# A change to a kernel

A Trainium2 kernel in raw Bass. Each change is traced through the code before it is run; then its result is given, and at the end why.

## The inputs

From the reference program:

~~~python
D_MODEL = 1024
BATCH = 1
SEQ = 256
DEPTH = 1
EPS = 1e-6
ROPE_THETA = 500000.0
ROPE_FRACTION = 4
ROT_HEAD_DIM = 64
ROPE_DIM = ROT_HEAD_DIM // ROPE_FRACTION
Q_BLOCK = 128
MAX_POS_OFFSET = 2048
DA_HEADS = 4
DA_QK_DIM = 64
DA_V_DIM = 2 * DA_QK_DIM
DA_WIDTH = DA_HEADS * DA_V_DIM
DS_HEADS = 8
DS_KV_HEADS = 2
DS_HEAD_DIM = 64
DS_WIDTH = DS_HEADS * DS_HEAD_DIM
IDX_HEADS = 8
IDX_DIM = 64
TOPK_MAX = 256
MEM_TOKENS = 256
MEM_HEADS = 4
MEM_HEAD_DIM = 128
MEM_WIDTH = MEM_HEADS * MEM_HEAD_DIM
PEER_HEADS = 8
PEER_N_KEYS = 128
PEER_N_EXPERTS = PEER_N_KEYS * PEER_N_KEYS
PEER_QUERY_DIM = 128
PEER_HALF = PEER_QUERY_DIM // 2
PEER_TOPK = 16
PEER_CHUNK = 128
DA_Q_COLS = DA_HEADS * 2 * DA_QK_DIM
DA_K_COLS = DA_HEADS * 2 * DA_QK_DIM
DA_V_COLS = DA_WIDTH
DS_Q_COLS = DS_WIDTH
DS_K_COLS = DS_KV_HEADS * DS_HEAD_DIM
DS_V_COLS = DS_KV_HEADS * DS_HEAD_DIM
IX_Q_COLS = IDX_HEADS * IDX_DIM
IX_K_COLS = IDX_DIM
IX_W_COLS = IDX_HEADS
GATE_COLS = 2 * D_MODEL
def setup_inputs(seed=0):
    out = dict(first_inputs(seed))
    for name, value in second_inputs(seed + 1).items():
        if name != "x":
            out[name + "_2"] = value
    return out
def setup_inputs(seed=0):
    import zlib
    import numpy as np
    out = dict(_drawn_inputs(seed))
    spreads = {}
    factors = {'da_subln_g': 3.205,
     'gate_bias': 5.436,
     'norm_mem_g': 8.0,
     'mem_kv_norm_g': 6.952,
     'norm_ffn_g': 2.803,
     'ffn_conv_b_2': 8.0,
     'ple_gate_norm_2': 5.828,
     'rw_a0_2': 4.268,
     'rw_k_k_2': 3.586,
     'rw_k_a_2': 2.727,
     'rw_ln_w_2': 3.106,
     'rw_ln_b_2': 8.0,
     'mla_q_norm_2': 8.0,
     'mla_kv_norm_2': 4.988}
    for name, (base, spread) in spreads.items():
        noise = np.random.default_rng([zlib.crc32(name.encode()), seed]).standard_normal(out[name].shape)
        drawn = base * np.exp(spread * noise) if base else spread * noise
        out[name] = __import__('jax').numpy.asarray(drawn.astype(out[name].dtype))
    for name, factor in factors.items():
        out[name] = (out[name] * factor).astype(out[name].dtype)
    return out
~~~

## The kernel

This version passes the check below. Parts that the changes do not touch are left out, as marked.

~~~python
import math
from contextlib import ExitStack, contextmanager
import numpy as np
import concourse.bass as bass
from concourse import mybir
F32 = mybir.dt.float32
I32 = mybir.dt.int32
U32 = mybir.dt.uint32
F32R = mybir.dt.float32r
BF16 = mybir.dt.bfloat16
ALU = mybir.AluOpType
ACT = mybir.ActivationFunctionType
AX = mybir.AxisListType.X
P = 128
T = 256
TT = T // P
D = 1024
DC = D // P
# ... lines 19 to 23 left out
RING = 4
# ... lines 25 to 28 left out
POSITIONS_AT = 65 * T
# ... lines 30 to 32 left out
L = 64
# ... lines 34 to 51 left out
PARAM_AT = {}
# ... lines 53 to 59 left out
CONST_AT = {c: i for i, c in enumerate(CONSTS)}
# ... lines 61 to 90 left out
N_GROUPS = _g
# ... lines 92 to 95 left out
        self.make, self.made, self.base, self.total = make, None, 0, 0
    @property
    def sem(self):
        self.made = self.made or self.make()
        return self.made
    def up(self, by=1):
        self.total += by
        return self.sem
    def at(self, n):
        return self.base + n
class Normed:
    def __init__(self, source, gain, chunks=DC, size=D, ready=(), keys=()):
        self.source, self.gain, self.chunks, self.size = source, gain, chunks, size
        self.ready, self.keys = ready, keys
# ... lines 110 to 115 left out
        self.place, self.rows = place, rows
# ... lines 117 to 120 left out
        self.source, self.sem, self.value, self.keys = source, sem, value, ()
# ... lines 122 to 125 left out
        self.source, self.ready, self.keys = source, ready, keys
# ... lines 127 to 131 left out
        self.ready, self.join, self.clear = ready, join, clear
class Times:
    def __init__(self, place, factor, first, onto=None):
        self.place, self.factor, self.first, self.onto = place, factor, first, onto
class Applied:
    def __init__(self, place, by, gain, to):
        self.place, self.by, self.gain, self.to = place, by, gain, to
# ... lines 139 to 143 left out
        self.at, self.until, self.banks, self.late = None, None, (), 0
# ... lines 145 to 164 left out
        self.place, self.tiles, self.rot = place, tiles, rot
# ... lines 166 to 170 left out
        self.place, self.gate, self.conv, self.taps, self.bias = place, gate, conv, taps, bias
class Unit:
    def __init__(self, mode, at, slot, place, chunks, tile, count, block, source):
        self.mode, self.at, self.slot, self.place, self.chunks = mode, at, slot, place, chunks
        self.tile, self.count, self.block, self.source = tile, count, block, source
        self.end = (block + chunks * count) // HALF
class Kernel:
    def __init__(self, nc, ctx, dram, out):
# ... lines 179 to 182 left out
        self.hn = sb("hn", [P, DC, T])
# ... lines 184 to 191 left out
        self.bank = [ctx.enter_context(nc.psum_tensor(f"bank{i}", [P, 512], F32)) for i in range(8)]
# ... lines 193 to 195 left out
        self.used = ctx.enter_context(nc.semaphore("weights_used"))
        self.sent = 0
        self.split = 0
        self.taken = 0
# ... lines 200 to 203 left out
        self.fetched = Counter(
            lambda: ctx.enter_context(nc.semaphore("fetched")))
# ... lines 206 to 222 left out
    def counter(self, name):
        if name not in self.counters:
            self.counters[name] = Counter(
                lambda: self.ctx.enter_context(self.nc.semaphore(name)))
        s = self.counters[name]
        s.base = s.total
        return s
    def chain(self, eng, name):
        if name not in self.chains:
            self.chains[name] = Counter(
                lambda: self.ctx.enter_context(self.nc.semaphore(f"{name}_chain")))
        c = self.chains[name]
        def link(ins):
            ins.then_inc(c.up(), 1)
            eng.wait_ge(c.sem, c.total)
        return link
    def param(self, name, chunk=0):
        at = PARAM_AT[name] + chunk
        return self.params[:, at:at + 1]
    def const(self, name):
        return self.consts[:, CONST_AT[name], :]
    def at(self, first, chunks, width=T):
        return self.arena[:, first:first + chunks * width].rearrange("p (c t) -> p c t", c=chunks)
# ... lines 246 to 255 left out
    def send(self, sp, g, at, source, it=0, turn=0):
# ... lines 257 to 269 left out
        to = self.ring[:, at, :].rearrange("p (k m f) -> p k m f", k=k, f=P)
# ... lines 271 to 275 left out
        lo = (q - tile) * k if chunks == DC else 0
# ... lines 277 to 282 left out
        end = min(split // 2 + RING, N_GROUPS)
# ... lines 284 to 304 left out
        at = slice((n % HALF) * P, (n % HALF + 1) * P)
# ... lines 306 to 310 left out
        at = slice((n % HALF) * P, (n % HALF + count) * P)
# ... lines 312 to 314 left out
        self.nc.tensor.matmul(to, lh, rh, start=start, stop=False, **more)
        self.nc.tensor.matmul(to, lh, rl, start=False, stop=False, **more)
        return self.nc.tensor.matmul(to, ll, rh, start=False, stop=stop, **more)
# ... lines 318 to 352 left out
        taken = self.taken
        for name, mode, source, place in jobs:
# ... lines 355 to 365 left out
        self.taken = taken
# ... lines 367 to 385 left out
        squared = [self.hn if s is not also else self.at(0, DC) for s, _, _ in norms]
# ... lines 387 to 389 left out
        summed = [self.bank[6 if s is also or i and beside is not None else 7][:, 0:T]
                  for i, (s, _, _) in enumerate(norms)]
# ... lines 392 to 413 left out
        rows = sorted({normed(u) for u, unit in enumerate(units)
                       if unit.mode == "tm" and normed(u) is not None})
# ... lines 416 to 429 left out
        def end(u, h):
            unit = units[u]
            tiles = unit.count if unit.mode == "tm" else min(unit.count, 2 * h + 2)
            return -(-(unit.block + unit.chunks * tiles) // HALF)
# ... lines 434 to 478 left out
        for source, at, chunks, start, _, slot in sources:
# ... lines 480 to 488 left out
        for i, (_, start, u) in enumerate(norms):
# ... lines 490 to 680 left out
                            nc.tensor.matmul(self.bank[6][:, 0:T], self.const("ones"),
                                             norm.squares[:, c, :], start=c == 0,
                                             stop=c == left - 1)
                        for c in range(left):
                            ins = nc.tensor.matmul(summed[i], self.const("ones"),
                                                   squared[i][:, c, :], start=c == 0,
                                                   stop=c == left - 1)
                        ins.then_inc(sums.up(), 1)
        state = {"kept": False, "inputs": 0, "folds": 0, "act": None, "dve": None}
# ... lines 690 to 926 left out
        bank = [b[:, :].rearrange("p (c t) -> p c t", c=2) for b in banks]
        gate, conv = gated.gate[:, u % 2, :, :], gated.conv[:, u % 2, :, :]
        each = inverse.unsqueeze(1).broadcast_to([P, 2, T])
# ... lines 930 to 950 left out
        source, to = half
# ... lines 952 to 954 left out
    def norm(self, source, gain, to, chunks=DC, size=D, eps=EPS, tokens=T):
# ... lines 956 to 975 left out
                    nc.tensor.matmul(ps, self.const("ones"), sq[:, c % 2, 0:tokens], start=c == 0,
                                     stop=c == chunks - 1).then_inc(sums.up(), 1)
# ... lines 978 to 990 left out
        tables = self.at(at, 2)
        self.sin, self.cos = tables[:, 0, :], tables[:, 1, :]
        loaded, gains, first_landed, soon_landed, kept = (
            self.counter(s) for s in ("loaded", "gains_landed", "ones_landed", "soon_landed",
                                     "positions_kept"))
        got, spread, angles, sines, dots, weights, exps = (
            self.counter(s) for s in ("positions_float", "positions_spread", "angles", "sines_made",
                                     "short_sums", "values_spread", "exps_made"))
# ... lines 999 to 1013 left out
        ones = CONST_AT["ones"]
# ... lines 1015 to 1034 left out
            nc.tensor.matmul(self.bank[7][:, 0:T], self.consts[0:1, CONST_AT["ones"], :], row,
                             start=True, stop=True).then_inc(spread.up(), 1)
            pe.wait_ge(dots.sem, dots.at(1))
            nc.tensor.matmul(self.bank[6][:, 0:2], self.consts[0:1, CONST_AT["ones"], :],
                             dot[:, 0:2], start=True, stop=True).then_inc(weights.up(), 1)
# ... lines 1040 to 1100 left out
        loaded, got, spread, kept, folded, angles = (
            self.counter(s) for s in ("positions_loaded", "positions_float", "positions_spread",
                                     "positions_kept", "angles_folded", "angles"))
# ... lines 1104 to 1110 left out
        def spread_positions(pe, bank):
            pe.wait_ge(got.sem, got.at(1))
            nc.tensor.matmul(bank, self.consts[0:1, CONST_AT["ones"], :], row, start=True, stop=True)\
                .then_inc(spread.up(), 1)
# ... lines 1115 to 1149 left out
    def attention_steps(self, tag, groups, work, kept, stat, places, fill=None, lam=None):
        nc = self.nc
        scored, scaled, expd, turned, held, mixed, normed, faced, done = (
            self.counter(f"{tag}_{s}") for s in ("dense_scored", "scaled", "dense_expd", "dense_probs_turned",
                                                 "probs_kept", "dense_mixed_values", "heads_normed",
                                                 "heads_turned", "ds_attention_out"))
# ... lines 1156 to 1185 left out
            def mix(f):
                _, _, keys, _, _, values, bank, col = flat[f]
                pe.wait_ge(held.sem, held.at(f + 1))
                if f in starts and starts.index(f) >= apart:
                    pe.wait_ge(normed.sem, normed.at(starts.index(f) - apart + 1))
                dv = values[0].shape[1]
                for j in range(keys // P):
                    ins = nc.tensor.matmul(self.bank[bank][:, col:col + dv],
                                           pt[f % 2][:, j * P:(j + 1) * P], values[j],
                                           start=j == 0, stop=j == keys // P - 1)
                ins.then_inc(mixed.up(), 1)
# ... lines 1197 to 1484 left out
    def memory(self, kmem, vm, *segments):
        x = self.x
        q, out = self.at(12 * T, 4), self.at(16 * T, 4)
        work = self.at(24 * T, 8)
# ... lines 1489 to 1507 left out
    def peer_scores(self):
        nc = self.nc
        x, hn = self.x, self.hn
# ... lines 1511 to 1514 left out
        scored = self.counter("dense_scored")
# ... lines 1516 to 1539 left out
    def expert_scores(self, sc, at):
        nc = self.nc
        hn = self.hn
# ... lines 1543 to 1545 left out
        shifted, expd, weighed, spun = (self.counter(s) for s in
                                        ("shifted", "dense_expd", "weights_made", "dense_probs_turned"))
        side, turned, number, one, less = self.choice_views()
# ... lines 1549 to 1557 left out
        with nc.Block(no_gpsimd_drain=True) as block:
# ... lines 1559 to 1622 left out
            def _(dve):
# ... lines 1624 to 1628 left out
                made = self.choose_experts(dve, sc, at, chosen)
# ... lines 1630 to 1655 left out
    def choose_experts(self, dve, sc, at, chosen):
# ... lines 1657 to 1664 left out
        made = [0]
# ... lines 1666 to 1668 left out
        def best(four, some, of):
# ... lines 1670 to 1675 left out
            for rest in (0, 8):
                part = slice(rest, rest + 8)
# ... lines 1678 to 1743 left out
    def expert_weights(self, hot):
        nc = self.nc
        turned, number, one, less = self.choice_views()[1:]
# ... lines 1747 to 1752 left out
        each = step * batch
# ... lines 1754 to 1756 left out
        with nc.Block(no_gpsimd_drain=True) as block:
            @block.scalar
            def _(act):
                def subtract(it, b):
# ... lines 1761 to 1792 left out
            def _(dve):
# ... lines 1794 to 1811 left out
                def merge(it, b):
                    dve.wait_ge(crossed.sem, it * step + crossed.at(b + 1))
                    part = scores[:, :, bass.ds(it * each + b * batch, batch)]
# ... lines 1815 to 1877 left out
    def expert_sum(self, s_high, s_low):
# ... lines 1879 to 1887 left out
        with nc.Block(no_gpsimd_drain=True) as block:
# ... lines 1889 to 1936 left out
            def _(dve):
# ... lines 1938 to 1955 left out
                for b in range(DC // 2):
                    part = self.x[:, 2 * b:2 * b + 2, :]
# ... lines 1958 to 1984 left out
    def mla(self, segments):
        nc = self.nc
        x, hn = self.x, self.hn
# ... lines 1988 to 1990 left out
        work = self.at(54 * T, 8)
# ... lines 1992 to 2000 left out
        turned = Roped(lambda n, c: q[:, n:n + c, :], 16, self.const("rot_2"), scaled[:, 0, :],
# ... lines 2002 to 2021 left out
    def key_rope_steps(self, one, keys, cos, sin, part, bank):
# ... lines 2023 to 2045 left out
        def act_steps(act):
            for i in range(count):
                if i in (2, 4):
                    act.wait_ge(roped.sem, roped.at(1))
                    some = keys[64:96, 4 * i - 8:4 * i - 4, :]
# ... lines 2051 to 2054 left out
    def hybrid(self):
        nc = self.nc
        x, hn = self.x, self.hn
        free = [0]
        def place(chunks, width=T):
            at = free[0]
            free[0] += chunks * width
            assert free[0] <= HYBRID_ROOM - 2 * T
            return self.at(at, chunks, width)
        out, rw = place(8), place(15)
# ... lines 2065 to 2073 stand in the diff
        mixing = self.mixing_steps(rw, mixed, keep, bent)
        mixing.at, mixing.until, mixing.banks = "hyb_fm", "lora", (0, 1, 2, 3, 4, 5)
        self.products([("hyb_rw", "fm", h, lambda n, c: rw[:, n:n + c, :]),
                       ("hyb_fm", "fm", h, lambda n, c: qk[:, n:n + c, :]),
                       ("hyb_v", "tm", h, lambda h, n, c: v[:, h, n * P:(n + c) * P]),
                       ("lora", "fm", Held(mixed[:, 12:13, :], bent.sem, bent.at(1)),
                        lambda n, c: lora[:, n:n + c, :]),
# ... lines 2081 to 2096 stand in the diff
        ready, faded, done = (self.counter(s) for s in ("output_ready", "tokens_faded", "tokens_mixed"))
        order = [12, 13, 14] + list(range(12))
# ... lines 2099 to 2103 left out
        def act_steps(act):
            for i in range(count):
                if i == 0:
                    act.wait_ge(ready.sem, ready.at(1))
# ... lines 2108 to 2119 left out
        def dve_steps(dve):
            for i in range(count):
                if i == 0:
                    nc.vector.tensor_scalar(keep[:, 0:15], mu, -1.0, 1.0, ALU.mult, ALU.add)\
                        .then_inc(ready.up(), 1)
                if 0 <= i - 1 < len(order):
                    c = order[i - 1]
                    dve.wait_ge(faded.sem, faded.at(i))
                    nc.vector.scalar_tensor_tensor(
                        out=mixed[:, c, 1:T], in0=rw[:, c, 0:T - 1], scalar=mu[:, c:c + 1],
# ... lines 2130 to 2136 stand in the diff
        H = 8
        C = math.exp(-0.5)
        r_, k_, v_ = mixed[:, 0:4, :], mixed[:, 4:8, :], mixed[:, 8:12, :]
        sw, a = lora[:, 0:4, :], lora[:, 4:8, :]
        cum, kk, reset, grow = spare[:, 0:4, :], spare[:, 4:8, :], spare[:, 8, :], spare[:, 9:13, :]
# ... lines 2142 to 2155 stand in the diff
                def score(h):
                    r, c = 64 * (h % 2), h // 2
                    if h >= 4:
                        pe.wait_ge(soft.sem, soft.at(h - 3))
# ... lines 2160 to 2164 left out
                    nc.tensor.matmul(bank[:, P:T], k[r:r + 64, c, 0:P], q[r:r + 64, c, P:T],
                                     start=True, stop=True)
# ... lines 2167 to 2197 stand in the diff
                self.token_sums(pe, bt, 7).then_inc(ready.up(), 1)
                for t in range(TT):
# ... lines 2200 to 2203 left out
                    ins.then_inc(turned.up(), 1)
                for h in range(4, H):
                    score(h)
                pe.wait_ge(rooted.sem, rooted.at(1))
# ... lines 2208 to 2223 stand in the diff
                    nc.scalar.activation(sw[:, c, :], sw[:, c, :], ACT.Sigmoid,
                                         bias=self.param("rw_w0_2", c)).then_inc(opened.up(), 1)
                for c in range(4):
                    nc.scalar.activation(a[:, c, :], a[:, c, :], ACT.Sigmoid,
                                         bias=self.param("rw_a0_2", c)).then_inc(opened.up(), 1)
                for h in range(H):
                    act.wait_ge(scored.sem, scored.at(h + 1))
                    bank = self.bank[h % 4][:, 0:W]
                    nc.scalar.activation(z_(h), bank, ACT.Copy, scale=64 ** -0.5).then_inc(zs.up(), 1)
                    nc.scalar.activation(l_(h), bank, ACT.Abs, scale=64 ** -0.5).then_inc(soft.up(), 1)
                    if h == 3:
                        act.wait_ge(turned.sem, turned.at(1))
                        nc.scalar.activation(v_tm[:, 0, :], self.bank[5][:, :], ACT.Copy)\
                            .then_inc(kept_act.up(), 1)
                        act.wait_ge(shrunk.sem, shrunk.at(1))
                        self.wide_root(size, by_head).then_inc(rooted.up(), 1)
                        act.wait_ge(decay.sem, decay.at(1))
                        nc.scalar.activation(grow, cum, ACT.Exp, scale=C)
                        nc.scalar.activation(at, at, ACT.Exp, scale=-C).then_inc(decays.up(), 1)
                act.wait_ge(spread.sem, spread.at(1))
                nc.scalar.activation(rt, cum, ACT.Exp, scale=-C).then_inc(decays.up(), 1)
# ... lines 2245 to 2272 stand in the diff
                nc.vector.scalar_tensor_tensor(out=centre, in0=self.const("head_ones"),
                                               scalar=-1.0 / 64, in1=self.const("ident"),
                                               op0=ALU.mult, op1=ALU.add)
                dve.wait_ge(raised.sem, raised.at(4))
                nc.vector.tensor_tensor(bt, kk, kk, ALU.mult).then_inc(squared.up(), 1)
                link(nc.vector.memset(reset, 1.0))
                link(nc.vector.memset(reset.rearrange("p (n l) -> p n l", l=L)[:, :, 0:1], 0.0))
                dve.wait_ge(opened.sem, opened.at(4))
                for c in range(4):
# ... lines 2282 to 2284 left out
                    ins.then_inc(raised.up(), 1)
# ... lines 2286 to 2303 left out
                ins.then_inc(squared.up(), 1)
                dve.wait_ge(spread.sem, spread.at(1))
                for s, bank in self.banks(5):
                    ins = nc.vector.tensor_tensor(kk[:, s, :], kk[:, s, :], bank, ALU.mult)
                ins.then_inc(used.up(), 1)
                dve.wait_ge(used.sem, used.at(1))
                link(nc.vector.tensor_tensor(bt, kk, a, ALU.mult))
                dve.wait_ge(decays.sem, decays.at(1))
                link(nc.vector.tensor_tensor(bt, bt, grow, ALU.mult))
                link(nc.vector.tensor_tensor(kt, k_, grow, ALU.mult))
                link(nc.vector.scalar_tensor_tensor(
# ... lines 2315 to 2335 stand in the diff
        return flat.rearrange("p (h d) -> p h d", d=64), flat.rearrange("p (t f) -> p t f", t=TT)
    def token_sums(self, pe, source, bank):
# ... lines 2338 to 2345 left out
    def over_heads(self, pe, values, bank):
        for c in range(4):
            for t in range(TT):
                each = values[:, t, c * P:(c + 1) * P]
# ... lines 2350 to 2357 left out
        return ins
    def banks(self, bank):
# ... lines 2360 to 2366 stand in the diff
        y = A2.rearrange("p m i -> p (m i)").rearrange("p (t f) -> p t f", t=TT)
        squares = B2.rearrange("p m i -> p (m i)").rearrange("p (t f) -> p t f", t=TT)
        ups, incl, low, up, _, off, one = range(7)
        rows = [slice(64 * j, 64 * j + 64) for j in range(2)]
        def of(m, b):
            return m[:, 4 * b:4 * b + 4, :]
# ... lines 2373 to 2379 stand in the diff
                    ins = nc.tensor.matmul(bank(b, second)[r, c, :], lhs[r, 4 * b + c, :],
                                           rhs[r, 4 * b + c, :], start=True, stop=True)
# ... lines 2382 to 2475 left out
        load, spread_positions, bank_free, table_steps, turn = self.table_steps(
            1, self.tables, out[:, 0:2, :], out[0:1, 2, :], out[0:1, 3, :].bitcast(I32))
        made, kept, seconds, turned, stood = (
            self.counter(s) for s in ("products_made", "products_kept", "scores_kept", "turned",
                                     "turned_kept"))
        turns = {2: [(0, 0), (0, 1), (1, 0), (1, 1)], 4: [(2, 0), (2, 1)]}
        sources = at, bt, kt
# ... lines 2483 to 2490 stand in the diff
        def quarter(number, lo):
            return self.bank[number][:, lo:lo + T].rearrange("p (c i) -> p c i", c=4)
        by_act = [n for n, step in enumerate(steps) if step[2] is not None]
        def seconds_by(n, b):
            return 4 * by_act.index(n) + b + 1
# ... lines 2496 to 2505 stand in the diff
                        if n - 1 in by_act:
                            pe.wait_ge(seconds.sem, seconds.at(seconds_by(n - 1, latest)))
                        if n == 3 and b == 0:
                            pe.wait_ge(stood.sem, stood.at(4))
                        if n == 8 and b == 0:
                            pe.wait_ge(stood.sem, stood.at(6))
                            bank_free(pe)
# ... lines 2513 to 2527 stand in the diff
                        for p in range(2):
# ... lines 2529 to 2535 stand in the diff
                                                           start=False, stop=True)
                    for n in chunks:
                        last[n].then_inc(held.up(), 1)
                def within(t):
# ... lines 2540 to 2546 stand in the diff
                    ins.then_inc(inside.up(), 1)
                def move(n):
                    for c in range(4):
                        for r in rows:
                            ins = nc.tensor.matmul(quarter(7, T * (n - 1))[r, c, :], C[r, 4 * n + c, :],
                                                   state[n - 1][r, c, :], start=True, stop=True)
                    ins.then_inc(chained.up(), 1)
# ... lines 2554 to 2565 stand in the diff
                hold((2,))
# ... lines 2567 to 2574 left out
                read(3)
# ... lines 2576 to 2582 stand in the diff
            def _(sp):
                load(sp)
            @block.scalar
            def _(act):
# ... lines 2587 to 2592 stand in the diff
                        act.wait_ge(made.sem, made.at(4 * n + b + 1))
                        second(b).then_inc(seconds.up(), 1)
# ... lines 2595 to 2602 stand in the diff
                                                 scale=self.param("rw_ln_w_2", c))\
                                .then_inc(scaled.up(), 1)
                    if n == 12:
                        turn(act)
# ... lines 2607 to 2613 stand in the diff
                    nc.scalar.activation(squares[:, t, :], y[:, t, :], ACT.Square)\
                        .then_inc(squared.up(), 1)
                    act.wait_ge(sized.sem, sized.at(t + 1))
                    some_sizes = size[:, 8 * t:8 * t + 8]
                    nc.scalar.activation(some_sizes, some_sizes, ACT.Sqrt).then_inc(rooted.up(), 1)
            @block.vector
# ... lines 2620 to 2630 stand in the diff
                            half = slice(n - 3, n - 1)
# ... lines 2632 to 2636 left out
                def end(n):
                    each = ends[:, :, 0].rearrange("p (c n) -> p c n", c=4)[:, :, n:n + 1]
                    return each.broadcast_to([P, 4, 64])
# ... lines 2640 to 2646 stand in the diff
                    return m[:, t, :].rearrange("p (h i) -> p h i", i=64)
                def measure(t):
                    each = size[:, 8 * t:8 * t + 8]
                    dve.wait_ge(squared.sem, squared.at(t + 1))
                    link(nc.vector.tensor_reduce(each, by_head(squares, t), AX, ALU.add))
                    link(nc.vector.tensor_scalar(each, each, 1.0 / 64, GN_EPS, ALU.mult, ALU.add))
                    nc.vector.reciprocal(each, each).then_inc(sized.up(), 1)
                def norm(t):
                    dve.wait_ge(rooted.sem, rooted.at(t + 1))
                    each = size[:, 8 * t:8 * t + 8].unsqueeze(2).broadcast_to([P, 8, 64])
                    nc.vector.tensor_tensor(by_head(y, t), by_head(y, t), each, ALU.mult)\
                        .then_inc(normed.up(), 1)
# ... lines 2659 to 2674 stand in the diff
                        join(0, rows[1])
                    dve.wait_ge(chained.sem, chained.at(n))
                    link(nc.vector.tensor_tensor(some, some, quarter(7, T * (n - 1)), ALU.add))
                    nc.vector.tensor_tensor(state[n], some, end(n), ALU.mult).then_inc(moved.up(), 1)
# ... lines 2679 to 2688 left out
    def last_norm(self, before, name):
        nc = self.nc
        x, hn = self.x, self.hn
        squares, sums, mean, root, gained, ready, stored = (
# ... lines 2693 to 2765 left out
def _constants():
# ... lines 2767 to 2775 left out
    made = {
# ... lines 2777 to 2860 left out
~~~

## The check

Each version is built for the chip and then run in the instruction-level simulator with its race detector on. The run must end, and the outputs must be finite and agree with the reference within bounds. A version can fail by a data race, a semaphore race, a deadlock, NaN or inf, wrong values, a read of memory that it has not written, or a refusal by the build. The simulator fills memory that was never written with NaN and refuses most reads of bytes that still belong to an earlier tile.

## Change 1, to the kernel above

~~~diff
--- before.py
+++ after.py
@@ -2065,9 +2065,10 @@
         gate, bonus, rt = place(4), place(4), place(4)
         at, bt, kt, ends = place(4), place(4), place(4), place(16, 4)
         v_tm, folded, centre = place(TT, 512), place(7, L), place(1, P)
+        v, work = place(TT, 512), place(16, 3 * P)
         start = free[0]
         mixed, keep, lora = place(15), place(1, 16)[:, 0, :], place(8)
-        qk, v, work = place(8), place(TT, 512), place(16, 3 * P)
+        qk = place(8)
         h = Twice(x, "final_norm_g", "attn_norm_2.0",
                   work.rearrange("p a b -> p (a b)")[:, 0:8 * T].rearrange("p (c t) -> p c t", t=T))
         bent = self.counter("lora_inputs_bent")
@@ -2081,16 +2082,17 @@
                        ("lora_g", "fm", Held(mixed[:, 13:15, :], bent.sem, bent.at(2)),
                         lambda n, c: gate[:, n:n + c, :])],
                       whole=x, beside=mixing)
-        self.branches(qk[:, 0:4, :], qk[:, 4:8, :], v, out[:, 0:4, :], work, mixed, lora, bonus, rt, at,
+        self.branches(qk[:, 0:4, :], qk[:, 4:8, :], work, mixed, lora, bonus, rt, at,
                       bt, kt, ends, v_tm, rw, folded, centre[:, 0, :])
         free[0] = start
-        tm = [place(TT, 512) for _ in range(3)] + [v_tm]
+        tm = [self.at(8 * T + n * TT * 512, TT, 512) for n in range(3)] + [v_tm]
         inverse, qb, qk_ = place(16, L), place(16, L), place(16, L)
         tnv, ta, gain = place(TT, 512), place(16, L), place(4)
         size = place(1, 16)[:, 0, :]
-        slots = [place(16, L) for _ in range(5)]
+        slots = [place(16, L) for _ in range(3)]
+        slots += [hn[:, n:n + 4, :].rearrange("p c (m i) -> p (c m) i", i=L) for n in (0, 4)]
         self.recurrence(at, bt, kt, rt, tm, inverse, qb, qk_, tnv, ta, slots, folded, bonus, gate, gain,
-                        ends, size, out[:, 4:8, :])
+                        ends, size, v, work, out[:, 0:4, :], out[:, 4:8, :])
         return out
     def mixing_steps(self, rw, mixed, keep, bent):
         nc = self.nc
@@ -2130,7 +2132,7 @@
                         in1=mixed[:, c, 1:T], op0=ALU.mult, op1=ALU.add).then_inc(done.up(), 1)
                 yield
         return Steps(count, pe_steps, act_steps, dve_steps)
-    def branches(self, q, k, v, out, work, mixed, lora, bonus, rt, at, bt, kt, ends, v_tm, spare,
+    def branches(self, q, k, work, mixed, lora, bonus, rt, at, bt, kt, ends, v_tm, spare,
                  folded, centre):
         nc = self.nc
         W = 3 * P
@@ -2142,14 +2144,12 @@
         size = spare[:, 13, 0:16]
         by_head, by_token = self.spread_views(rt)
         z_, l_ = (lambda h: work[:, h, :]), (lambda h: work[:, 8 + h, :])
-        names = ("dense_scored", "scores_kept", "softplus_parts", "exps_made", "parts_scaled", "bent_parts",
-                 "sums_made", "shifted", "dense_expd", "dense_mixed_values", "ds_attention_out", "gates_open",
+        names = ("dense_scored", "scores_kept", "softplus_parts", "exps_made", "gates_open",
                  "weights_made", "squares_ready", "square_sums_ready", "mean_ready", "root_ready",
-                 "values_spread", "sizes_used", "short_sums", "choice_made", "turned", "turned_act",
-                 "turned_dve")
-        (scored, zs, soft, eased, logged, logs, summed, argued, expd, mixes, taken, opened, raised,
-         squared, ready, shrunk, rooted, spread, used, decay, decays, turned, kept_act, kept_dve) = (
-            self.counter(s) for s in names)
+                 "values_spread", "sizes_used", "short_sums", "turned", "turned_act", "turned_dve")
+        (scored, zs, soft, eased, opened, raised, squared, ready, shrunk, rooted, spread, used, decay,
+         turned, kept_act, kept_dve) = (self.counter(s) for s in names)
+        decays = self.counter("choice_made")
         with nc.Block(no_gpsimd_drain=True) as block:
             @block.tensor
             def _(pe):
@@ -2167,31 +2167,6 @@
                     nc.tensor.matmul(bank[:, T:W], keep, own, start=True, stop=False)
                     nc.tensor.matmul(bank[:, T:W], k[r:r + 64, c, P:T], q[r:r + 64, c, P:T],
                                      start=False, stop=True).then_inc(scored.up(), 1)
-                def suffix(h):
-                    pe.wait_ge(logs.sem, logs.at(h + 1))
-                    if h < 4:
-                        pe.wait_ge(soft.sem, soft.at(h + 5))
-                    else:
-                        pe.wait_ge(argued.sem, argued.at(h - 3))
-                    bank, l = self.bank[h % 4], l_(h)
-                    suf = self.const("suffix")
-                    nc.tensor.matmul(bank[:, 0:P], suf, l[:, 0:P], start=True, stop=True)
-                    nc.tensor.matmul(bank[:, P:T], suf, l[:, P:T], start=True, stop=False)
-                    nc.tensor.matmul(bank[:, P:T], self.const("ones"), l[:, T:W], start=False,
-                                     stop=True)
-                    nc.tensor.matmul(bank[:, T:W], suf, l[:, T:W], start=True, stop=True)\
-                        .then_inc(summed.up(), 1)
-                def mix(h):
-                    pe.wait_ge(expd.sem, expd.at(h + 1))
-                    if h % 2 == 0 and h >= 4:
-                        pe.wait_ge(taken.sem, taken.at(h // 2 - 1))
-                    r, w = 64 * (h % 2), z_(h)
-                    bank = self.bank[(4, 7)[h // 2 % 2]]
-                    vh = lambda j: v[:, j, 64 * h:64 * h + 64]
-                    nc.tensor.matmul(bank[r:r + 64, 0:P], vh(0), w[:, 0:P], start=True, stop=True)
-                    nc.tensor.matmul(bank[r:r + 64, P:T], vh(0), w[:, P:T], start=True, stop=False)
-                    nc.tensor.matmul(bank[r:r + 64, P:T], vh(1), w[:, T:W], start=False, stop=True)\
-                        .then_inc(mixes.up(), 1)
                 for h in range(4):
                     score(h)
                 pe.wait_ge(squared.sem, squared.at(1))
@@ -2208,16 +2183,9 @@
                 pe.wait_ge(kept_act.sem, kept_act.at(1))
                 pe.wait_ge(kept_dve.sem, kept_dve.at(1))
                 self.over_heads(pe, by_token, 5).then_inc(spread.up(), 1)
-                for h in range(4):
-                    suffix(h)
                 pe.wait_ge(squared.sem, squared.at(2))
                 pe.wait_ge(used.sem, used.at(1))
                 self.head_sums(pe, sw, 5).then_inc(ready.up(), 1)
-                for h in range(4, H):
-                    suffix(h)
-                pe.wait_ge(shrunk.sem, shrunk.at(1))
-                for h in range(H):
-                    mix(h)
             @block.scalar
             def _(act):
                 for c in range(4):
@@ -2245,28 +2213,13 @@
                 for h in range(H):
                     act.wait_ge(soft.sem, soft.at(h + 1))
                     nc.scalar.activation(l_(h), l_(h), ACT.Exp, scale=-1.0).then_inc(eased.up(), 1)
-                for h in range(H):
-                    act.wait_ge(eased.sem, eased.at(h + 1))
-                    nc.scalar.activation(l_(h), l_(h), ACT.Ln, bias=1.0).then_inc(logged.up(), 1)
                 for j in range(2):
                     r, own = slice(64 * j, 64 * j + 64), CONST_AT["up_strict"]
                     nc.scalar.activation(folded[r, 0:6, :], self.consts[r, own:own + 6, r], ACT.Copy)
                     nc.scalar.activation(folded[r, 6, :], self.const("ident")[r, r], ACT.Copy)
-                for h in range(H):
-                    act.wait_ge(argued.sem, argued.at(h + 1))
-                    nc.scalar.activation(z_(h), z_(h), ACT.Exp).then_inc(expd.up(), 1)
             @block.vector
             def _(dve):
                 link = self.chain(dve, "dve")
-                def softplus(h):
-                    dve.wait_ge(zs.sem, zs.at(h + 1))
-                    dve.wait_ge(logged.sem, logged.at(h + 1))
-                    nc.vector.scalar_tensor_tensor(out=l_(h), in0=z_(h), scalar=0.0, in1=l_(h),
-                                                   op0=ALU.max, op1=ALU.add).then_inc(logs.up(), 1)
-                def argue(h):
-                    dve.wait_ge(summed.sem, summed.at(h + 1))
-                    nc.vector.tensor_tensor(z_(h), z_(h), self.bank[h % 4][:, 0:W], ALU.subtract)\
-                        .then_inc(argued.up(), 1)
                 for c in range(4):
                     nc.vector.tensor_scalar(kk[:, c, :], k_[:, c, :], self.param("rw_k_k_2", c), None,
                                             ALU.mult).then_inc(raised.up(), 1)
@@ -2315,21 +2268,12 @@
                     out=at.rearrange("p c t -> p (c t)"), in0=kk.rearrange("p c t -> p (c t)"),
                     scalar=-1.0, in1=at.rearrange("p c t -> p (c t)"), op0=ALU.mult, op1=ALU.mult))
                 dve.wait_ge(decays.sem, decays.at(2))
-                nc.vector.tensor_copy(ends[:, :, 0].rearrange("p (c n) -> p c n", c=4),
-                                      rt.rearrange("p c (n l) -> p c n l", l=L)[:, :, :, L - 1])
-                for h in range(H + 2):
-                    if h < H:
-                        softplus(h)
-                    if h >= 2:
-                        argue(h - 2)
+                link(nc.vector.tensor_copy(ends[:, :, 0].rearrange("p (c n) -> p c n", c=4),
+                                           rt.rearrange("p c (n l) -> p c n l", l=L)[:, :, :, L - 1]))
                 link(nc.vector.tensor_tensor(rt, rt, r_, ALU.mult))
                 dve.wait_ge(ready.sem, ready.at(2))
                 for s, bank in self.banks(5):
                     nc.vector.tensor_tensor(bonus[:, s, :], bank, v_[:, s, :], ALU.mult)
-                for c in range(H // 2):
-                    dve.wait_ge(mixes.sem, mixes.at(2 * c + 2))
-                    nc.vector.tensor_copy(out[:, c, :], self.bank[(4, 7)[c % 2]][:, 0:T])\
-                        .then_inc(taken.up(), 1)
     @staticmethod
     def spread_views(chunks):
         flat = chunks.rearrange("p c t -> p (c t)")
@@ -2360,7 +2304,7 @@
         return [(slice(2 * b, 2 * b + 2),
                  self.bank[bank + b][:, :].rearrange("p (c t) -> p c t", c=2)) for b in range(2)]
     def recurrence(self, at, bt, kt, rt, tm, W, qb, qk, tnv, ta, slots, folded, bonus, gate, gain,
-                   ends, size, out):
+                   ends, size, v, work, dense, out):
         nc = self.nc
         A, B, C, A2, B2 = slots
         at_tm, b_tm, k_tm, v_tm = tm
@@ -2373,7 +2317,7 @@
         def masked(i):
             return folded[:, i, :].unsqueeze(1).broadcast_to([P, 4, L])
         def bank(b, second):
-            return self.bank[2 * b + second][:, 0:T].rearrange("p (c i) -> p c i", c=4)
+            return self.bank[b][:, second * T:second * T + T].rearrange("p (c i) -> p c i", c=4)
         def product(b, second, lhs, rhs):
             for c in range(4):
                 for r in rows:
@@ -2483,8 +2427,13 @@
         held, chained, moved, inside, inside_kept, outside, joined, squared, sized, rooted, normed, \
             scaled = (self.counter(s) for s in (
                 "sums_made", "state_read", "state_moved", "parts_turned", "outputs_kept",
-                "dense_mixed_values", "gained", "squares_ready", "mean_ready", "root_ready",
+                "output_ready", "gained", "squares_ready", "mean_ready", "root_ready",
                 "values_spread", "parts_scaled"))
+        logged, logs, summed, argued, expd, mixes, taken = (self.counter(s) for s in (
+            "softplus_parts", "bent_parts", "dense_scored", "shifted", "dense_expd",
+            "dense_mixed_values", "ds_attention_out"))
+        heads, wide = 8, 3 * P
+        z_, l_ = (lambda h: work[:, h, :]), (lambda h: work[:, 8 + h, :])
         done = len(steps)
         state = [A[:, 4 * n:4 * n + 4, :] for n in range(3)]
         some = A[:, 12:16, :]
@@ -2496,10 +2445,38 @@
         with nc.Block(no_gpsimd_drain=True) as block:
             @block.tensor
             def _(pe):
+                def suffix(h):
+                    pe.wait_ge(logs.sem, logs.at(h + 1))
+                    if h >= 2:
+                        pe.wait_ge(argued.sem, argued.at(h - 1))
+                    bank, l = self.bank[6 + h % 2], l_(h)
+                    suf = self.const("suffix")
+                    nc.tensor.matmul(bank[:, 0:P], suf, l[:, 0:P], start=True, stop=True)
+                    nc.tensor.matmul(bank[:, P:T], suf, l[:, P:T], start=True, stop=False)
+                    nc.tensor.matmul(bank[:, P:T], self.const("ones"), l[:, T:wide], start=False,
+                                     stop=True)
+                    nc.tensor.matmul(bank[:, T:wide], suf, l[:, T:wide], start=True, stop=True)\
+                        .then_inc(summed.up(), 1)
+                def mix(h):
+                    pe.wait_ge(expd.sem, expd.at(h + 1))
+                    if h % 2 == 0 and h >= 4:
+                        pe.wait_ge(taken.sem, taken.at(h // 2 - 1))
+                    r, w = slice(64 * (h % 2), 64 * (h % 2) + 64), z_(h)
+                    lo = h // 2 % 2 * T
+                    vh = lambda j: v[:, j, 64 * h:64 * h + 64]
+                    nc.tensor.matmul(self.bank[4][r, lo:lo + P], vh(0), w[:, 0:P], start=True, stop=True)
+                    nc.tensor.matmul(self.bank[4][r, lo + P:lo + T], vh(0), w[:, P:T], start=True,
+                                     stop=False)
+                    nc.tensor.matmul(self.bank[4][r, lo + P:lo + T], vh(1), w[:, T:wide], start=False,
+                                     stop=True).then_inc(mixes.up(), 1)
                 for n, (make, _, _) in enumerate(steps):
                     for b in range(4):
                         if n in pairs and b % 2:
                             continue
+                        if b == 2 and 0 <= n - 3 < heads:
+                            suffix(n - 3)
+                        if b == 2 and 0 <= n - 6 < heads:
+                            mix(n - 6)
                         latest = b + (1 if n in pairs else 0)
                         if n:
                             pe.wait_ge(kept.sem, kept.at(4 * (n - 1) + latest + 1))
@@ -2513,15 +2490,14 @@
                         for ins in make(b) if n in pairs else [make(b)]:
                             ins.then_inc(made.up(), 1)
                     for j, (i, t) in enumerate(turns.get(n, [])):
-                        if n - 1 in by_act:
-                            pe.wait_ge(seconds.sem, seconds.at(seconds_by(n - 1, j)))
                         for c in range(4):
                             ins = nc.tensor.transpose(
-                                self.bank[2 * j + 1][:, c * P:(c + 1) * P],
+                                self.bank[4 + j][:, c * P:(c + 1) * P],
                                 sources[i][:, c, t * P:(t + 1) * P], self.const("ident"))
                         ins.then_inc(turned.up(), 1)
                     if n == 5:
-                        spread_positions(pe, self.bank[7][:, 0:T])
+                        pe.wait_ge(stood.sem, stood.at(6))
+                        spread_positions(pe, self.bank[5][:, 0:T])
                 def hold(chunks):
                     last = {}
                     for c in range(4):
@@ -2529,7 +2505,7 @@
                             for n in chunks:
                                 t, r = n // 2, rows[n % 2]
                                 each = slice(64 * (2 * c + p), 64 * (2 * c + p) + 64)
-                                to = quarter(1 + 2 * n, 0)[rows[p], c, :]
+                                to = quarter(4 + n, 0)[rows[p], c, :]
                                 nc.tensor.matmul(to, b_tm[r, t, each], tnv[r, t, each], start=True,
                                                  stop=False)
                                 last[n] = nc.tensor.matmul(to, k_tm[r, t, each], v_tm[r, t, each],
@@ -2540,7 +2516,7 @@
                     for h in range(8):
                         each, m = slice(64 * h, 64 * h + 64), 4 * (2 * t + h % 2) + h // 2
                         for r in rows:
-                            to = self.bank[4 * t][r, each]
+                            to = self.bank[t][r, each]
                             nc.tensor.matmul(to, qb[r, m, :], tnv[r, t, each], start=True, stop=False)
                             ins = nc.tensor.matmul(to, qk[r, m, :], v_tm[r, t, each], start=False,
                                                    stop=True)
@@ -2554,12 +2530,13 @@
                 def read(n):
                     for c in range(4):
                         for p in range(2):
-                            ins = nc.tensor.matmul(quarter(2 + 4 * p, T * (n // 2))[rows[n % 2], c, :],
+                            ins = nc.tensor.matmul(quarter(2 + p, T * (n // 2))[rows[n % 2], c, :],
                                                    rt[rows[p], c, L * n:L * n + L],
                                                    state[n - 1][rows[p], c, :], start=True, stop=True)
                     ins.then_inc(outside.up(), 1)
                 pe.wait_ge(kept.sem, kept.at(4 * (done - 1) + 2))
                 pe.wait_ge(seconds.sem, seconds.at(seconds_by(by_act[-1], 3)))
+                pe.wait_ge(taken.sem, taken.at(heads // 2))
                 hold((0, 1))
                 within(0)
                 pe.wait_ge(kept.sem, kept.at(4 * (done - 1) + 4))
@@ -2576,7 +2553,7 @@
                 for t in range(TT):
                     pe.wait_ge(normed.sem, normed.at(t + 1))
                     for c in range(4):
-                        ins = nc.tensor.transpose(self.bank[1 + 2 * t][:, c * P:(c + 1) * P],
+                        ins = nc.tensor.transpose(self.bank[4 + t][:, c * P:(c + 1) * P],
                                                   y[:, t, c * P:(c + 1) * P], self.const("ident"))
                     ins.then_inc(turned.up(), 1)
             @block.sync
@@ -2587,6 +2564,8 @@
                 for c in range(4):
                     nc.scalar.activation(bonus[:, c, :], bonus[:, c, :], ACT.Identity,
                                          bias=self.param("rw_ln_b_2", c)).then_inc(scaled.up(), 1)
+                for h in range(heads):
+                    nc.scalar.activation(l_(h), l_(h), ACT.Ln, bias=1.0).then_inc(logged.up(), 1)
                 stands = 0
                 for n, (_, _, second) in enumerate(steps):
                     for b in range(4) if second is not None else ():
@@ -2595,8 +2574,16 @@
                     for j, (i, t) in enumerate(turns.get(n, [])):
                         stands += 1
                         act.wait_ge(turned.sem, turned.at(stands))
-                        nc.scalar.activation(tm[i][:, t, :], self.bank[2 * j + 1][:, :], ACT.Copy)\
+                        nc.scalar.activation(tm[i][:, t, :], self.bank[4 + j][:, :], ACT.Copy)\
                             .then_inc(stood.up(), 1)
+                    if 0 <= n - 4 < heads:
+                        act.wait_ge(argued.sem, argued.at(n - 4 + 1))
+                        nc.scalar.activation(z_(n - 4), z_(n - 4), ACT.Exp).then_inc(expd.up(), 1)
+                    if n in (8, 10, 12, 14):
+                        c = n // 2 - 4
+                        act.wait_ge(mixes.sem, mixes.at(2 * c + 2))
+                        nc.scalar.activation(dense[:, c, :], self.bank[4][:, c % 2 * T:c % 2 * T + T],
+                                             ACT.Copy).then_inc(taken.up(), 1)
                     if n == 4:
                         for c in range(4):
                             nc.scalar.activation(gain[:, c, :], gate[:, c, :], ACT.Copy,
@@ -2607,7 +2594,7 @@
                         nc.scalar.activation(self.small[:, T:T + 1], self.const("ones")[:, 0:1], ACT.Sqrt)
                 for t in range(TT):
                     act.wait_ge(inside.sem, inside.at(t + 1))
-                    nc.scalar.activation(y[:, t, :], self.bank[4 * t][:, :], ACT.Copy)\
+                    nc.scalar.activation(y[:, t, :], self.bank[t][:, :], ACT.Copy)\
                         .then_inc(inside_kept.up(), 1)
                 for t in range(TT):
                     act.wait_ge(joined.sem, joined.at(t + 1))
@@ -2620,11 +2607,22 @@
             def _(dve):
                 self.dve_wait = dve.wait_ge
                 link = self.chain(dve, "dve")
-                tables = table_steps(dve, self.bank[7][:, 0:T])
+                tables = table_steps(dve, self.bank[5][:, 0:T])
                 for n, (_, take, _) in enumerate(steps):
                     for b in range(4):
                         dve.wait_ge(made.sem, made.at(4 * n + b + 1))
                         take(b).then_inc(kept.up(), 1)
+                        if b == 0 and 0 <= n - 1 < heads:
+                            h = n - 1
+                            dve.wait_ge(logged.sem, logged.at(h + 1))
+                            nc.vector.scalar_tensor_tensor(out=l_(h), in0=z_(h), scalar=0.0, in1=l_(h),
+                                                           op0=ALU.max, op1=ALU.add)\
+                                .then_inc(logs.up(), 1)
+                        if b == 2 and 0 <= n - 4 < heads:
+                            h = n - 4
+                            dve.wait_ge(summed.sem, summed.at(h + 1))
+                            nc.vector.tensor_tensor(z_(h), z_(h), self.bank[6 + h % 2][:, 0:wide],
+                                                    ALU.subtract).then_inc(argued.up(), 1)
                         if n == 4 and b == 3 or n >= 6 and b % 2:
                             next(tables, None)
                         if n in (3, 5) and b == 3:
@@ -2640,7 +2638,7 @@
                 def join(t, r):
                     for p in range(2):
                         part = y[r, t, :].rearrange("p (c q i) -> p c q i", q=2, i=64)[:, :, p, :]
-                        ins = nc.vector.tensor_tensor(part, part, quarter(2 + 4 * p, T * t)[r, :, :],
+                        ins = nc.vector.tensor_tensor(part, part, quarter(2 + p, T * t)[r, :, :],
                                                       ALU.add)
                     ins.then_inc(joined.up(), 1)
                 def by_head(m, t):
@@ -2659,16 +2657,16 @@
                 def leave(t):
                     now = slice(t * P, t * P + P)
                     dve.wait_ge(turned.sem, turned.at(6 + t + 1))
-                    faces = self.bank[1 + 2 * t][:, :].rearrange("p (c t) -> p c t", c=4)
+                    faces = self.bank[4 + t][:, :].rearrange("p (c t) -> p c t", c=4)
                     link(nc.vector.tensor_tensor(out[:, :, now], faces, gain[:, :, now], ALU.mult))
                     nc.vector.tensor_tensor(out[:, :, now], out[:, :, now], bonus[:, :, now], ALU.add)
                 dve.wait_ge(held.sem, held.at(1))
-                nc.vector.tensor_tensor(state[0], quarter(1, 0), end(0), ALU.mult)\
+                nc.vector.tensor_tensor(state[0], quarter(4, 0), end(0), ALU.mult)\
                     .then_inc(moved.up(), 1)
                 for n in (1, 2):
                     dve.wait_ge(moved.sem, moved.at(n))
                     dve.wait_ge(held.sem, held.at(n + 1))
-                    link(nc.vector.tensor_tensor(some, state[n - 1], quarter(1 + 2 * n, 0), ALU.add))
+                    link(nc.vector.tensor_tensor(some, state[n - 1], quarter(4 + n, 0), ALU.add))
                     if n == 2:
                         dve.wait_ge(outside.sem, outside.at(1))
                         dve.wait_ge(inside_kept.sem, inside_kept.at(1))
~~~

### Trace

1. The hunks in order.
- `hybrid`: `v` and `work` move ahead of `start`. `tm` moves to 8T..20T, over `rw`. Two of the five slots become views of `hn`. `recurrence` gains `v, work, out[:, 0:4, :]`.
- `branches`: loses suffix, mix, Ln, softplus, argue, the final Exp and the output copy. Its names list shrinks, and the `ends` copy is now linked.
- `recurrence`: `bank(b, second)` becomes a half of bank b, so the products use banks 0-3. Turns use 4-7, suffix 6/7, mix bank 4, positions bank 5, hold 4-6, within 0/1, read 2/3 and the last transposes 4/5. Seven counters are added and `outside` is renamed "output_ready".

2. Counter names in `branches`. The list has five names up to "gates_open", five to "root_ready" and six more, making 16. The tuple runs from `scored` to `kept_dve`, also 16. Position by position, `opened` is gates_open, `used` is sizes_used, `decay` is short_sums, and `decays` is made separately. In `recurrence` the seven new names do not repeat any of the twelve or the five beside them; `outside` left "dense_mixed_values" so that `mixes` could take it. `counter` sets `s.base = s.total`, so reuse from an earlier block counts on from there.

3. Do removed increments leave a wait behind? `logs`, `summed`, `argued`, `expd`, `mixes` and `taken` lose both sides in `branches`. `shrunk` keeps its ACT wait. `eased` is incremented and no longer awaited, which is harmless. The `ends` copy reads `rt` and the next DVE instruction rewrites it; `link` now orders the two.

4. Memory. `out` is 0..8T and `rw` is 8T..23T. `tm` takes three lots of 1024 = 4T from 8T, ending at 20T inside `rw`, which `branches` used as `spare` and has finished with. `work` and `v` lie before `start`, so resetting `free[0]` cannot hand out their bytes. The `hn` slots are four chunks of four 64-wide pieces, giving 16 × 64, the shape of `place(16, L)`. The peak grows about 5T to near 118T against `HYBRID_ROOM - 2 * T`; that constant is not printed, so no total can be formed.

5. Who writes `z_` and `l_`? ACT in `branches` writes z (scaled scores) and l (Abs, then Exp with scale -1). The Block ends before `recurrence` opens its own. There Ln runs for all eight heads, then DVE waits `logged.at(h + 1)` and forms max(z,0)+l. The values match the removed code. `table_steps` takes scratch from `out`, which is chunks 4:8, while `dense` is chunks 0:4: no overlap.

6. Could the interleaving deadlock? Head 0: softplus at DVE n=1, suffix at PE n=3, argue at DVE n=4 b=2, Exp at ACT n=4, mix at PE n=6. Each waiter sits at or after its producer's trip. Middle, head 4: suffix at PE n=7 waits `argued.at(3)`, which DVE gives at n=6 b=2. Mix at n=10 waits `taken.at(1)`, given by ACT at n=8 after `mixes.at(2)`, from PE n=7. Last, head 7: suffix n=10, argue and Exp n=11, mix n=13, copy n=14. This needs at least 15 steps; the list `steps` is left out.

7. Are banks 4-7 free at each handover? Turns at n=2 fill 4-7; PE waits `stood.at(4)` at n=3 b=0 before suffix(0) into bank 6 at b=2. Turns at n=4 refill 4 and 5; `stood.at(6)` at n=5 precedes both positions in bank 5 and mix(0) in bank 4. suffix(h) waits until head h-2 was argued out of the same bank. Before hold, PE waits `taken.at(4)`, and `bank_free` ran at n=8. The last `kept` wait follows argue(7) at n=11 in DVE order if the step count of step 6 holds, freeing 6 and 7. These handovers close.

8. Written-bits. In mix the columns `lo + P:lo + T` open with `start=True` and add at once; nothing else is issued into bank 4 between. suffix has the same form. `product` uses only single start-and-stop matmuls, so two halves in one bank lose no partial sum there. Other makers are left out.

9. Row tiles. hold gives chunk n its own bank 4+n. read uses bank 2+p for contraction rows `rows[p]`. Two row tiles do not write the same bank and quadrant. In `product` the contraction rows and the output partitions are both r, so the quadrants differ.

10. Two engines in one bank: bank 4. ACT at n=8 with c=0 waits `mixes.at(2)` and reads `self.bank[4][:, 0:T]` over all partitions. PE's mix(2) at n=8 b=2 writes `self.bank[4][0:64, T:2T]`. Its guard is `if h % 2 == 0 and h >= 4`, so h=2 and h=3 wait only for `expd`. `expd.at(3)` comes from ACT n=6, before the copy. Does another wait order them? PE at n=8 waits `kept` of step 7, earlier than the copy. The first `taken` wait is mix(4) at n=10. So a PE write and an ACT read of one bank, on partitions 0-63, have no order. Later, mix(4) waits for copy 0 but copy 1 at ACT n=10 is likewise free against it. In the removed code the pairs alternated banks 4 and 7, so the next pair never shared a bank with the one being copied.

11. The Trainium skill, on its PSUM page, states that two different engines touching the same bank and 32-partition quadrant at once collide even on disjoint columns, and that the hardware neither arbitrates nor stalls. Disjoint halves therefore do not close step 10.

12. The same question for banks 0-3. After `made.at(4n+b+1)`, DVE's `take(b)` and ACT's `second(b)` both start with no order between them. Formerly the halves stood in banks 2b and 2b+1; now both are in bank b. Which operands `take` and `second` read is left out, but a half named by `second` in the same bank makes this a read-against-read pair, which the page counts too.

13. The remainder. within(1) in bank 1 follows the last `kept`. read(3) needs state 2, which DVE writes after `join(0, rows[1])`. The final transposes into 4 and 5 come after those states were formed.

14. Weighing. Semaphore counts, value order and byte lifetimes close on the printed lines, apart from the unseen room and step count. The open fault is sharing a PSUM bank by halves: certain to be unordered in step 10, and probable in step 12 on earlier trips. Byte ranges never overlap, so a detector that compares only addresses would let the version through; one that compares banks would report it. The forecast is a PSUM bank conflict, with real doubt on that account.

Verdict before the run: it fails with a data race (chance of passing: 45 in 100).

### Result

The version failed with a data race.

~~~text
PsumBankConflict: PSUM bank conflict (core 0): DVE READ(bank0) and the earlier Activation READ(bank0) both use PSUM bank 0, partitions 0-31, and nothing orders them: the earlier instruction is Activation instruction #1525 and engine DVE is only synchronized with Activation instructions through #1512.
Prior Instruction I-10388 : ACT Activation wait:S[products_made]>=69 out=[dt.float32@hn_set+1024:[[2048, 128], [1, 256]]] in=[dt.float32@bank0_set+256:[[512, 128], [1, 256]], 0, 1, 0] func=ActivationFunctionType.Copy  update:S[scores_kept]++1
Current Instruction I-10509 : DVE TensorCopy wait:S[products_made]>=69 out=[dt.float32@hn_set:[[2048, 128], [1, 256]]] in=[dt.float32@bank0_set:[[512, 128], [1, 256]]]  update:S[products_kept]++1
~~~

## Trying a fix

Step 12 found this fault: `products_made>=69` is the base of 64 that `expert_weights` left, plus 4·1+0+1, so step 1, b=0. ACT's `second` reads bank0 from column 256 (`scores_kept`) while DVE's `take` reads columns 0-255 (`products_kept`), both behind `made` only. DVE must wait for `seconds`. Step 10's sharing of bank 4 is mended by alternating banks 4 and 5.

~~~diff
--- before.py
+++ after.py
@@ -2463,11 +2463,10 @@
                         pe.wait_ge(taken.sem, taken.at(h // 2 - 1))
                     r, w = slice(64 * (h % 2), 64 * (h % 2) + 64), z_(h)
-                    lo = h // 2 % 2 * T
+                    bank = self.bank[4 + h // 2 % 2]
                     vh = lambda j: v[:, j, 64 * h:64 * h + 64]
-                    nc.tensor.matmul(self.bank[4][r, lo:lo + P], vh(0), w[:, 0:P], start=True, stop=True)
-                    nc.tensor.matmul(self.bank[4][r, lo + P:lo + T], vh(0), w[:, P:T], start=True,
-                                     stop=False)
-                    nc.tensor.matmul(self.bank[4][r, lo + P:lo + T], vh(1), w[:, T:wide], start=False,
-                                     stop=True).then_inc(mixes.up(), 1)
+                    nc.tensor.matmul(bank[r, 0:P], vh(0), w[:, 0:P], start=True, stop=True)
+                    nc.tensor.matmul(bank[r, P:T], vh(0), w[:, P:T], start=True, stop=False)
+                    nc.tensor.matmul(bank[r, P:T], vh(1), w[:, T:wide], start=False, stop=True)\
+                        .then_inc(mixes.up(), 1)
                 for n, (make, _, _) in enumerate(steps):
                     for b in range(4):
@@ -2583,5 +2582,5 @@
                         c = n // 2 - 4
                         act.wait_ge(mixes.sem, mixes.at(2 * c + 2))
-                        nc.scalar.activation(dense[:, c, :], self.bank[4][:, c % 2 * T:c % 2 * T + T],
+                        nc.scalar.activation(dense[:, c, :], self.bank[4 + c % 2][:, 0:T],
                                              ACT.Copy).then_inc(taken.up(), 1)
                     if n == 4:
@@ -2612,4 +2611,6 @@
                     for b in range(4):
                         dve.wait_ge(made.sem, made.at(4 * n + b + 1))
+                        if n in by_act:
+                            dve.wait_ge(seconds.sem, seconds.at(seconds_by(n, b)))
                         take(b).then_inc(kept.up(), 1)
                         if b == 0 and 0 <= n - 1 < heads:
~~~

DVE now reads each product bank after ACT has left it, and PE already waits for both. Pair 1 of the mixes enters bank 5 at n=8 b=2, after `bank_free` at b=0; `taken` guards pairs 2 and 3. The new wait could deadlock only if ACT's `turn` at n=12 needs a table step that DVE gives after the next step with a `second`. Left-out makers may hide another conflict, so doubt remains. Chance of passing: 76 in 100.

The patched version passed the check.

The run bears out step 12's pair and shows that the guessed table-step deadlock does not arise; the patched version was not run on a chip. The wait cures the fault; it gives up the overlap of `take` and `second` on one quarter. ACT's wait before `second(b)`, on `kept` in place of `made`, is another place. "could deadlock only if" is too strong: `second` is left out too. The bank 4 and 5 hunk was not tested alone.

## Why change 1 failed

The Trainium skill's PSUM page decides it: two engines on one bank and 32-partition quadrant collide, reads against reads and disjoint columns included. Before the change the two halves stood in banks `2 * b + second`, so the shared `made` value was enough. The page says colliding readers mostly get wrong data, with an error raised, so a chip would be harmed where the reads overlap in time (not run).

The trace in hindsight. The forecast was right, and step 12 decided it. It left open which operands `take` and `second` read, since those lines are left out; the message names both halves of bank0. Step 14 ranked step 10 above it, but the message reports step 12's pair.

Step 10 is false about its pair, the bank 4 copy against mix(2): it asked only whether mix(2) waits for the copy. At n=8 ACT runs Exp(4) before the copy and waits `argued.at(5)`; DVE gives that at n=8 b=2 after `made.at(4 * n + b + 1)`, and PE issues that product after mix(2), so mix(2) precedes the copy. The same chain through Exp(6) puts mix(4) before copy 1, which step 10 calls free against it, and step 14's "certain" rests on step 10.

A pair that the printed lines do leave open is copy 0 against mix(3), which at n=9 writes partitions 64-127 of bank 4 and waits for nothing after that copy. No run reported it, and the patched version no longer has it, since that mix now writes bank 5.

Settled: the checker compares banks and partitions, so step 14's doubt about one that compares only addresses falls away. Step 4's room and step 6's step count rested on left-out lines; the patch alters neither, and the patched version passed.

To carry over. When a change packs two results into halves of one PSUM bank, list which engines read or write each half on the same 32-partition quadrant, and look for an order between every two of them, by one wait or by a chain of waits; a shared wait on the producer orders neither reader against the other.
